# A change to a kernel

A Trainium2 kernel in raw Bass. Each change is traced through the code before it is run; then its result is given, and at the end why.

## The inputs

From the reference program:

~~~python
D_MODEL = 2048
BATCH = 1
SEQ = 256
DEPTH = 1
MEM_LEN = 256
EPS = 1e-6
POOL_WINDOWS = (2, 4, 8, 16)
POOL_GROUP_DIM = D_MODEL // 8
POOL_DIM = POOL_GROUP_DIM * len(POOL_WINDOWS)
HGRN_DK = 128
HGRN_DV = 128
HGRN_HEADS = D_MODEL // 256
HGRN_DIM = HGRN_HEADS * HGRN_DK
MIX_DIM = POOL_DIM + HGRN_DIM
IN_DIM = POOL_DIM + 4 * HGRN_DIM
CHUNK = 64
XATTN_HEADS = 4
XATTN_HEAD_DIM = D_MODEL // XATTN_HEADS
N_GROUPS = 4
EXPERTS_PER_GROUP = 4
N_EXPERTS = N_GROUPS * EXPERTS_PER_GROUP
TOP_K_INNER = 2
D_EXPERT = D_MODEL // 4
DEPTH_2 = 2
GRID_W = 64
D_MIX = D_MODEL
N_MIXERS = 4
D_GROUP = D_MIX // N_MIXERS
HEAD_DIM = 64
N_NA_HEADS = D_GROUP // HEAD_DIM
N_RET_HEADS = D_GROUP // HEAD_DIM
N_FFT_GROUPS = 4
FFT_GROUP_DIM = D_GROUP // N_FFT_GROUPS
NA_KH_MAX = 8
NA_KW = 16
RET_CHUNK = 128
CONV_WIDTH = 31
ROPE_BASE = 10000.0
N_IN_PIECES = 13
D_IN = N_IN_PIECES * D_GROUP
_drawn_inputs = setup_inputs
def setup_inputs(seed=0):
    out = dict(first_inputs(seed))
    for name, value in second_inputs(seed + 1).items():
        if name != "x":
            out[name + "_2"] = value
    return out
def setup_inputs(seed=0):
    import zlib
    import numpy as np
    out = dict(_drawn_inputs(seed))
    spreads = {}
    factors = {'norm_mix': 2.734,
     'pool_scale': 3.293,
     'hgrn_norm': 3.107,
     'norm_xattn': 4.638,
     'norm_mem': 8.0,
     'norm_ffn': 3.586,
     'norm_g_2': 8.0,
     'b_ada_2': 6.231,
     'na_rel_bias_2': 8.0,
     'conv_b_2': 8.0,
     'conv_ln_g_2': 8.0,
     'conv_ln_b_2': 8.0,
     'final_g_2': 5.522}
    for name, (base, spread) in spreads.items():
        noise = np.random.default_rng([zlib.crc32(name.encode()), seed]).standard_normal(out[name].shape)
        drawn = base * np.exp(spread * noise) if base else spread * noise
        out[name] = __import__('jax').numpy.asarray(drawn.astype(out[name].dtype))
    for name, factor in factors.items():
        out[name] = (out[name] * factor).astype(out[name].dtype)
    return out
~~~

## The kernel

This version passes the check below. Parts that the changes do not touch are left out, as marked.

~~~python
from contextlib import ExitStack
import numpy as np
import concourse.bass as bass
from concourse import mybir
F32 = mybir.dt.float32
F16 = mybir.dt.float16
I32 = mybir.dt.int32
ALU = mybir.AluOpType
ACT = mybir.ActivationFunctionType
AX = mybir.AxisListType
P = 128
T = 256
TT = T // P
D = 2048
KC = D // P
# ... lines 16 to 19 left out
ROOMS = RAW + 4
# ... lines 21 to 32 left out
D_EXP = 512
TILES = 4
SLOT = P // 2
SPARE = 3
PLACES = (TILES + 1) * P
ROWS_SORTED = (GROUPS + SPARE) * SLOT
HALF_EXP = D_EXP // 2
GATE_UP = 2 * PER_GROUP * 8
MOE_STEPS = GATE_UP + 4 * PER_GROUP * 2
LAYERS = 2
PIECES = 13
Z_ORDER = [10, 11, 2, 3, 4, 6, 7, 8, 0, 5, 12, 1, 9]
FFT_AFTER, PW_AFTER = 45, 48
Z_UNITS = (7, 8, 10, 11)
N_SUMS = LAYERS * 3
GRID_W, NA_KW, NA_KH = 64, 16, 8
REL_H, REL_W = 2 * NA_KH - 1, 2 * NA_KW - 1
TAPS = 31
TAPS_AT = {**{m: 4 for m in range(11, 20)}, 20: 6, 21: 3, 22: 5, 23: 6, 24: 3, 25: 5, 26: 6, 27: 3, 28: 3, 29: 6, 30: 2,
           31: 6, 32: 2, 33: 6, 34: 3, 35: 4, 36: 4, 37: 4, 38: 7}
DH = 64
NEG = -1.0e30
def constants():
    p, t = np.arange(P), np.arange(T)
    out = {"ident": np.eye(P)}
    ang = 2 * np.pi * np.outer(p, p) / P
    out["dft_ch"] = np.concatenate([np.cos(ang), np.sin(ang)], 1)
    ang = 2 * np.pi * (np.outer(t, t) % T) / T
    norm = 1.0 / np.sqrt(T * P)
    for name, m in (("dft_cos", np.cos(ang) * norm), ("dft_nsin", -np.sin(ang) * norm)):
        out[name] = m.reshape(TT, P, T).transpose(1, 0, 2).reshape(P, TT * T)
# ... lines 64 to 77 stand in the diff
    out["causal"] = (p[:, None] % SUB <= np.arange(SUB)[None, :]) * 1.0
    out["upper"] = (p[:, None] <= p[None, :]) * 1.0
    out["home"] = np.tile(SLOT * np.arange(GROUPS), (P, 1))
    out["spare"] = np.tile(np.repeat(np.arange(SPARE), GROUPS - 1), (P, 1))
    out["prio"] = np.tile(np.arange(4, 0, -1), (P, 1))
    out["pool_first"] = np.concatenate([np.tile(w / np.minimum(t[:max(POOL_WINDOWS)] + 1, w), (P, 1)) for w in POOL_WINDOWS], 1)
    out["pair"] = (p[:, None] // DH == p[None, :] // DH) * 1.0
    return {n: np.ascontiguousarray(v, dtype=np.float32) for n, v in out.items()}
ROWS = [("norm_mix", 16), ("pool_scale", 8), ("hgrn_lb_logits", 16), ("hgrn_norm", 1), ("norm_xattn", 16),
        ("norm_mem", 16), ("norm_ffn", 16), ("norm_final", 16), ("c_2", 16), ("norm_g_2", 32),
        ("b_ada_2", 96), ("conv_w_2", 248), ("conv_b_2", 8), ("conv_ln_g_2", 8), ("conv_ln_b_2", 8),
        ("final_g_2", 16)]
N_ROWS = sum(n for _, n in ROWS)
STREAM = [("w_in", 40, True), ("pool_w", 1, False), ("w_out", 16, True), ("wk", 16, True), ("wq", 16, True),
          ("wv", 16, True), ("wo", 16, True), ("moe", 2 * MOE_STEPS, True)]
for _l in range(LAYERS):
    STREAM += [(f"z{_l}", 52, True), (f"fft{_l}", 1, False), (f"pw{_l}", 1, False),
               (f"mix{_l}", 16, True)]
def places():
    out, b, s = {}, 0, 0
    for name, n, split in STREAM:
        out[name] = (b, s, n)
        b, s = b + n, s + n * split
    out["pool_w"] = (out["w_in"][0] + POOL_AFTER + 1, 0, 1)
    for l in range(LAYERS):
        b = out[f"z{l}"][0]
        out[f"fft{l}"] = (b + FFT_AFTER + 1, 0, 1)
        out[f"pw{l}"] = (b + PW_AFTER + 2, 0, 1)
    return out
def raw_rooms():
    (first, _, n), total = places()["moe"], sum(n for _, n, _ in STREAM)
    rooms, uses, last = [], [0] * ROOMS, [-1] * ROOMS
    for b in range(total):
# ... lines 111 to 115 left out
        uses[r], last[r] = uses[r] + 1, b
        rooms.append((r, uses[r]))
# ... lines 118 to 163 left out
def build(nc, A, table, const_at, columns, router, out):
    ctx = ExitStack()
    with ctx:
# ... lines 167 to 169 left out
        def S(name):
            if name not in sems:
                sems[name] = ctx.enter_context(nc.semaphore(name))
            return sems[name]
# ... lines 174 to 180 left out
        ada_mm, ada_mod = S("ada_mm"), S("ada_mod")
        bank_free = [S(f"bank_free{j}") for j in range(4)]
# ... lines 183 to 189 left out
        Z = sb("Z", [P, 52, T])
        Y = sb("Y", [P, KC, T])
# ... lines 192 to 197 left out
        Zf, Yf = Z[:, :, :].rearrange("p c t -> p (c t)"), Y[:, :, :].rearrange("p c t -> p (c t)")
# ... lines 199 to 212 left out
        xs_hi, xs_lo = (Zf[:, k * KC * ROWS_SORTED // 2:(k + 1) * KC * ROWS_SORTED // 2].bitcast(F16).rearrange("p (c n) -> p c n", n=ROWS_SORTED) for k in range(2))
        HID = Zf[:, 8192:8192 + TILES * D_EXP].rearrange("p (k n) -> p k n", n=D_EXP)
        y_hi, y_lo = (Zf[:, k * 1024:(k + 1) * 1024].bitcast(F16).rearrange("p (k n) -> p k n", n=512) for k in range(2))
        hid_at = [H[:, k * 1024:(k + 1) * 1024] for k in range(4)] + [Zf[:, c * T:c * T + 1024] for c in (28, 48)] + [Yf[:, k * 1024:(k + 1) * 1024] for k in range(2)]
        raw_at = [raw[:, r, :] for r in range(RAW)] + [w3, Yf[:, 0:BLK], Yf[:, BLK:2 * BLK], Zf[:, 40 * T:48 * T]]
        hid_t = [a[:, 0:2 * ROWS_SORTED].bitcast(F16).rearrange("p (c n) -> p c n", n=ROWS_SORTED) for a in hid_at]
        slot_index = w2[:, 0:PLACES]
        place = w2[:, PLACES:3 * PLACES].rearrange("p (a n) -> p a n", a=TT)
        place_h = Zf[:, 48 * T:48 * T + ROWS_SORTED].bitcast(F16).rearrange("p (a n) -> p a n", a=TT)
        ring_hi = [w0.bitcast(F16), w_hi[:, :, :].rearrange("p a n -> p (a n)")]
        ring_lo = [w1.bitcast(F16), w_lo[:, :, :].rearrange("p a n -> p (a n)")]
        PC = sb("PC", [P, N_ROWS])
        ones = sb("ones", [P, P])
        eps = sb("eps", [P, 1])
        one_h = sb("one_h", [P, 1], F16)
        ada_hi = sb("ada_hi", [P, ADA_N], F16)
        NS = sb("NS", [P, 3, T])
        ssum, nstd, rstd = NS[:, 0, :], NS[:, 1, :], NS[:, 2, :]
        RW = sb("RW", [P, KC, GROUPS + N_EXP])
        RT = sb("RT", [P, 224])
        OWNER = sb("OWNER", [P, SPARE], I32)
        PT = sb("PT", [P, TILES + 1, T], F16)
        MOD = sb("MOD", [P, LAYERS, 3 * KC])
        GAIN = sb("GAIN", [P, KC])
        LG = sb("LG", [P, 96])
        NAS = sb("NAS", [P, 32])
        CMB = sb("CMB", [P, TT * N_EXP])
        W2 = W[:, 0:BLK].bitcast(F16).rearrange("p (c t) -> p c t", t=T), W[:, BLK:2 * BLK].bitcast(F16).rearrange("p (c t) -> p c t", t=T)
        mh, ml = W2
        na_bias = W[:, 0:2 * BLK].rearrange("p (q h k) -> p q h k", q=TT, k=T)
        nv = w3[:, 1024:2048].rearrange("p (a n) -> p a n", a=TT)
# ... lines 244 to 250 stand in the diff
        HI_AT = {"ga": 0, "pt": KC, "t": KC + 3, "y": KC + 3 + 4 * TILES}
        LO_AT = {"ga": 0, "weight": KC, "t": KC + 1, "y": KC + 1 + 4 * TILES}
        SQ_AT = {"x": 0, "wo": 4, "two": 12, "mix0": 18, "mix1": 26}
        ADD_AT = {"x": 0, "wo": 2, "two": 8, "mix0": 12, "mix1": 18}
        r_all, r_first, r_diag = MB[:, 1, 0:T], MB[:, 2, 0:T], NS[:, 0, :]
        def width(k):
            return D_EXP if k < 3 else HALF_EXP
        def turned_at(k):
            return slice(k * P, min(k * P + P, ROWS_SORTED))
        def bank(b):
            return GB[:, b % 8, :] if b % 8 < 4 else MB[:, b % 8 - 4, :]
        def gate_bank(j, k):
            return bank(k)[:, 0:width(k)]
        def up_bank(j, k):
            return bank(4 + k)[:, 0:width(k)]
        def turned_bank(j, k):
            return bank(4 + k)[:, 0:width(k)]
        def out_bank(q, k):
            return bank(4 * (q % 2) + k)[:, 0:width(k)]
        def unsorted_bank(q, b):
            return bank(4 * (q % 2) + 2 + b)
        def gather_bank(c, low):
            return bank((5, 6, 7, 4)[2 * (c % 2) + low])[:, 0:ROWS_SORTED]
        def const(name, rows=P):
            at, n = const_at[name]
            return CT[0:rows, at:at + n]
        ident = const("ident")
        row_at, n = {}, 0
        for name, k in ROWS:
            row_at[name] = n
# ... lines 281 to 286 left out
        uses = bank_uses()
# ... lines 288 to 317 left out
        def rows_of_head(h):
            return slice(DH * (h % 2), DH * (h % 2) + DH)
        def nth(m, first, every, count=4):
            k = (m - first) // every
            return [k] if (m - first) % every == 0 and 0 <= k < count else []
        def where(ph, j):
            b, s, _ = at[ph]
            if ph in ("z0", "z1"):
                return b + j + (j > FFT_AFTER) + (j > PW_AFTER), s + j
            if ph == "w_in":
                return b + j + (j > POOL_AFTER), s + j
            return b + j, s + j
        def taken(eng, ph, j):
            r, n = rooms[where(ph, j)[0]]
# ... lines 332 to 337 left out
        def done(eng, ph, j, i=0):
            s = where(ph, j)[1]
            eng.wait_ge(block_done[s % SPL], s // SPL + 1 + 2 * i)
        def pieces_in(eng, k):
            for u in range(2):
                eng.wait_ge(bank_free[u], k)
        def evicted(eng, l, i):
            for u in range(2):
                eng.wait_ge(bank_free[u], uses[f"z{l}"][u] + i + 1)
        def read_out(eng, ph):
            for b in range(4):
                eng.wait_ge(bank_free[b], uses[ph][b])
# ... lines 350 to 360 left out
        def _(sp):
# ... lines 362 to 365 left out
            def load(ph, j, src):
                r, n = rooms[where(ph, j)[0]]
                if n > 1:
                    sp.wait_ge(raw_taken[r], n - 1)
                elif r == 4:
                    sp.wait_ge(ada_mod, 7)
# ... lines 372 to 439 left out
        def _(gp):
            gp.memset(ones[:, :], 1.0).then_inc(S("fills"), 1)
            gp.memset(eps[:, :], EPS).then_inc(S("fills"), 1)
            gp.memset(one_h[:, :], 1.0).then_inc(S("fills"), 1)
            gp.wait_ge(S("fills"), 3)
            gp.wait_ge(S("sq"), 4)
            gp.dma_start(RW[:, :, :].rearrange("p c n -> p (c n)"), router).then_inc(S("router_in"), 16)
            for k, name in enumerate(("ret_logit_fwd_2", "ret_logit_bwd_2")):
                gp.dma_start(LG[:, 16 * k:16 * k + 16], A[name].rearrange("a b -> (a b)").partition_broadcast(P)).then_inc(S("logits_in"), 16)
            gp.wait_ge(ada_mm, 1)
            gp.memset(w3, 0.0).then_inc(S("bd_zeros"), 1)
            u, sums_at = Z[:, 0:8, :], (Z[:, 24:32, :], Y[:, 0:8, :])
            fills = [3]
            def link(ins):
                ins.then_inc(S("fills"), 1)
                fills[0] += 1
            def trailing(k, c, e):
                src, dst = (u if k == 0 else sums_at[(k - 1) % 2]), sums_at[k % 2]
                d = 1 << k
                link(gp.tensor_copy(dst[:, c:e, 0:d], src[:, c:e, 0:d]))
                link(gp.tensor_tensor(dst[:, c:e, d:], src[:, c:e, d:], src[:, c:e, 0:T - d], ALU.add))
                gp.wait_ge(S("fills"), fills[0])
            def pooled(g):
                w, tr = POOL_WINDOWS[g], sums_at[g % 2][:, 2 * g:2 * g + 2, :]
                n = max(POOL_WINDOWS)
                link(gp.tensor_tensor(tr[:, :, 0:n], tr[:, :, 0:n], const("pool_first")[:, None, n * g:n * g + n].broadcast_to([P, 2, n]), ALU.mult))
                gp.wait_ge(S("fills"), fills[0])
                link(gp.tensor_scalar(tr, tr, 1.0 / w, None, ALU.mult))
                gp.wait_ge(S("fills"), fills[0])
                gp.tensor_tensor(Y[:, 2 * g:2 * g + 2, :], tr, u[:, 2 * g:2 * g + 2, :], ALU.subtract).then_inc(S("pooled"), 1)
            gp.wait_ge(S("consts"), 16)
            pieces_in(gp, 7)
            trailing(0, 0, 4)
            gp.wait_ge(S("q_inter"), 1)
            pooled(0)
            trailing(1, 2, 4)
            pooled(1)
            pieces_in(gp, 8)
            for k in range(3):
                trailing(k, 4, 8)
            pooled(2)
            trailing(3, 6, 8)
            pooled(3)
            gp.wait_ge(S("mix_lo"), 4)
            gp.dma_start(Yf, A["mem"]).then_inc(S("mem_in"), 16)
            gp.wait_ge(ada_used[1], 7 * ADA_STEPS // 2)
            gp.dma_start(slot_index, A["slot_index"]).then_inc(S("index_in"), 16)
# ... lines 487 to 492 stand in the diff
                b, s = where(ph, j)
                r, n = rooms[b]
                act.wait_ge(raw_full[r], 16 * n)
                if ph == "moe":
                    act.wait_ge(block_done[s % SPL], s // SPL - 1)
                    if j < 2:
                        act.wait_ge(S("x_o"), 2 * X_HEADS)
                    w = ring_hi[j // 2 % 2][:, j % 2 * BLK:j % 2 * BLK + BLK]
                else:
                    act.wait_ge(block_done[s % SPL], s // SPL + 2 * i)
                    w = w_hi[:, s % SPL, :]
                act.activation(w, raw_at[r], ACT.Copy, scale=W_SCALE).then_inc(hi_done, 1)
                if (ph, j) in parts_due:
                    ada_high(parts_due[ph, j])
            def ada_high(u):
                for k in range(2):
                    act.wait_ge(ada_used[k], (u + 1) * ADA_STEPS // 2)
                if u:
                    act.wait_ge(ada_mm, u)
                act.activation(ada_hi[:, :], ada_sums(u), ACT.Copy).then_inc(S("ada_hi"), 1)
            def root(n):
                act.wait_ge(S("norm_var"), n)
                act.activation(nstd, ssum, ACT.Sqrt).then_inc(S("norm_std"), 1)
            def token_root(n, var=r_var, root_at=r_root):
                act.wait_ge(S("norm_var"), n)
                act.activation(root_at, var, ACT.Sqrt).then_inc(S("norm_std"), 1)
            def normed_hi(base, src, ph, shift=None):
                for q in range(8):
                    act.wait_ge(S("norm_h"), base + q + 1)
                    if shift is None:
                        ins = act.activation(xh[:, 2 * q:2 * q + 2, :], src[:, 2 * q:2 * q + 2, :], ACT.Copy)
# ... lines 524 to 543 left out
            Y1 = Y[:, 8:16, :].rearrange("p h t -> p (h t)")
            def evict_in(i, u):
                done(act, "w_in", piece_end("w_in", i, u))
                c = 4 * IN_ORDER[i] + 2 * u
                if c // 8 == 3:
                    act.activation(v_in[:, :, T * (c - 24) // 2:T * (c - 24) // 2 + T], GB[:, u, :].rearrange("p (a n) -> p a n", a=TT),
                                   ACT.Copy, scale=INV).then_inc(bank_free[u], 1)
                    return
                f = ACT.Sigmoid if c // 8 == 2 else ACT.Silu if c // 8 in (1, 4) else ACT.Copy
                act.activation(Z[:, c:c + 2, :], GB[:, u, :].rearrange("p (c t) -> p c t", t=T), f, scale=INV).then_inc(bank_free[u], 1)
# ... lines 554 to 577 left out
            def exp_running():
                act.activation(Y[:, 0:8, :].rearrange("p h t -> p (h t)"), w1, ACT.Exp).then_inc(S("exp_a"), 1)
# ... lines 580 to 618 left out
            def hgrn_hi(g):
                act.wait_ge(S("hgrn_y"), g - 1)
                act.activation(zh[:, 4 * g:4 * g + 4, :], Y[:, 4 * g:4 * g + 4, :], ACT.Copy).then_inc(S("mix_hi"), 1)
# ... lines 622 to 690 left out
            for m in range(2, 16):
                split("w_out", m)
                if 8 <= m < 12:
                    if m == 8:
                        done(act, "w_in", 39)
                    parts(1, m - 8, xh, Y)
                if m == 15:
                    for b in range(2):
                        act.wait_ge(bank_free[b], uses["w_out"][b] + 3)
                    act.activation(Zn[:, 0:12, :], XT[:, 0:12, :], ACT.Square).then_inc(S("early_sq"), 1)
            for m in range(16):
# ... lines 702 to 711 left out
                if m >= 12:
                    parts(2, m - 12, qh, Y)
# ... lines 714 to 748 left out
            def pair_squares(p, ph="wo"):
                act.wait_ge(bank_free[p % 2], uses[ph][p % 2] + p // 2 + 1)
# ... lines 751 to 861 left out
            for l in range(LAYERS):
                normed_hi(16 + 8 * l, Y, f"z{l}", shift=lambda c: MOD[:, l, c:c + 1])
                ph = f"z{l}"
                def evict(i, u):
                    done(act, ph, piece_end(ph, i, u))
                    n = Z_ORDER[i]
                    if n in (4, 8):
                        if l and n == 4 and u == 0:
                            act.wait_ge(ada_mm, 10)
                        act.activation((nv, rv)[n // 8][:, :, u * T:u * T + T], GB[:, u, :].rearrange("p (a n) -> p a n", a=TT),
                                       ACT.Copy, scale=INV).then_inc(bank_free[u], 1)
                        return
                    f = ACT.Sigmoid if n == 11 else ACT.Silu if n in (1, 5, 9, 12) else ACT.Copy
                    act.activation(Z[:, 4 * n + 2 * u:4 * n + 2 * u + 2, :], GB[:, u, :].rearrange("p (c t) -> p c t", t=T),
                                   f, scale=INV).then_inc(bank_free[u], 1)
# ... lines 877 to 894 left out
                def decay_back(c):
                    if c == 0:
                        act.wait_ge(S("tap"), 4 * TAPS * l + 4)
                    if c == 3:
                        act.wait_ge(S("ret_pv"), 4 * l + 1)
                    for k in range(2):
                        h = 2 * c + k
                        act.activation(decays(c)[:, k, :], const("behind"), ACT.Copy, scale=LG[:, 16 + 8 * l + h:17 + 8 * l + h]).then_inc(S("decay_e"), 1)
# ... lines 903 to 930 left out
                def ret_root():
                    act.wait_ge(S("ret_ms"), l + 1)
                    act.activation(Z[:, 24:28, :], MB[:, 0:2, :].rearrange("p b (a k) -> p (b a) k", k=T), ACT.Ln, bias=eps[:, :],
                                   scale=1.0 / DH).then_inc(S("ret_std"), 1)
                    act.wait_ge(S("ret_std"), 2 * l + 1)
                    act.activation(Z[:, 24:28, :], Z[:, 24:28, :], ACT.Exp, scale=-0.5).then_inc(S("ret_std"), 1)
                def mixed_hi(n, c, e):
                    act.wait_ge(S("mixed"), 5 * l + n)
                    act.activation(mh[:, c:e, :], Y[:, c:e, :], ACT.Copy).then_inc(S("mix_hi"), 1)
# ... lines 940 to 1001 left out
        def _(dve):
            steps = [0]
            def link(ins, wait=True):
                steps[0] += 1
                ins.then_inc(S("dve_step"), 1)
                if wait:
                    dve.wait_ge(S("dve_step"), steps[0])
# ... lines 1009 to 1021 left out
            def ada_add(u):
                dve.wait_ge(ada_mm, u + 1)
                mod = MOD[:, u // 6, u % 6 * 8:u % 6 * 8 + 8]
                if u % 6 < 4:
                    dve.tensor_tensor(mod, ada_bank(u), col("b_ada_2", 8 * u, 8), ALU.add).then_inc(ada_mod, 1)
                    return
                link(dve.tensor_tensor(mod, ada_bank(u), col("b_ada_2", 8 * u, 8), ALU.add))
                dve.tensor_scalar(mod, mod, INV, None, ALU.mult).then_inc(ada_mod, 1)
            adds = {("w_in", 22): 0, ("wk", 10): 1, ("wq", 9): 2, ("wv", 3): 3, ("wv", 13): 4, ("wo", 8): 5,
                    ("z0", 20): 7, ("z0", 33): 8, ("mix0", 14): 9, ("z1", 20): 10, ("z1", 33): 11}
            def split(ph, j, i=0):
                b, s = where(ph, j)
# ... lines 1034 to 1130 left out
            Y1 = Y[:, 8:16, :].rearrange("p h t -> p (h t)")
# ... lines 1132 to 1178 left out
            YA = Y[:, 0:8, :].rearrange("p h t -> p (h t)")
# ... lines 1180 to 1203 left out
            def masked(t):
# ... lines 1205 to 1208 left out
                causal = const("causal")
                for c in range(4):
                    for half in range(2):
                        r = slice(SUB * c, SUB * c + HALF + half * HALF)
                        s = slice(half * HALF, half * HALF + HALF)
                        at_ = slice(SUB * c + half * HALF, SUB * c + half * HALF + HALF)
# ... lines 1215 to 1256 left out
            def hgrn_gate(g):
                pieces_in(dve, 10)
                dve.scalar_tensor_tensor(Y[:, 4 * g:4 * g + 4, :], Z[:, 24 + 4 * g:28 + 4 * g, :], col("hgrn_norm"), chunks(w2)[:, 4 * g - 8:4 * g - 4, :],
                                         ALU.mult, ALU.mult).then_inc(S("hgrn_y"), 1)
            def hgrn_lo(g):
                dve.wait_ge(S("mix_hi"), g + 1)
                dve.tensor_tensor(zl[:, 4 * g:4 * g + 4, :], Y[:, 4 * g:4 * g + 4, :], zh[:, 4 * g:4 * g + 4, :], ALU.subtract).then_inc(S("mix_lo"), 1)
            def memory_sum(k):
                dve.wait_ge(S("norm_sq"), k + 1)
                for n in (4, 2):
                    link(dve.tensor_tensor(Y[:, 8:8 + n, :], Y[:, 8:8 + n, :], Y[:, 8 + n:8 + 2 * n, :], ALU.add))
                dve.tensor_tensor(NS[:, k, :], Y[:, 8, :], Y[:, 9, :], ALU.add).then_inc(S("norm_sum"), 1)
# ... lines 1269 to 1327 left out
            def evict_x(i, u, ph="w_out"):
                done(dve, ph, piece_end(ph, i, u))
                x = XT[:, 4 * i + 2 * u:4 * i + 2 * u + 2, :]
                dve.scalar_tensor_tensor(x, GB[:, u, :].rearrange("p (c t) -> p c t", t=T), INV, x, ALU.mult, ALU.add).then_inc(bank_free[u], 1)
# ... lines 1332 to 1345 left out
            def evict_low(ph, i, u):
                dve.wait_ge(S("ev_hi"), 8 * ("wk", "wq", "wv").index(ph) + 2 * i + u + 1)
                hi, src = x_part(ph, i, u, 0)
                dve.scalar_tensor_tensor(x_part(ph, i, u, 1)[0], src, INV, hi, ALU.mult, ALU.subtract).then_inc(bank_free[u], 1)
# ... lines 1350 to 1364 left out
            for m in range(2, 16):
# ... lines 1366 to 1374 left out
                if 6 <= m < 10:
                    apply(1, m - 6, Y, lambda c: col("norm_mem", c), Y)
                if 11 <= m < 15:
                    lows(1, m - 11, xl, xh, Y)
            for m in range(16):
# ... lines 1380 to 1395 left out
                if 10 <= m < 14:
                    apply(2, m - 10, XT, lambda c: col("norm_xattn", c), Y)
                if m >= 13:
                    lows(2, m - 13, ql, qh, Y)
            for m in range(16):
# ... lines 1401 to 1404 left out
                if m == 0:
                    lows(2, 3, ql, qh, Y)
# ... lines 1407 to 1440 left out
            dve.wait_ge(bank_free[1], uses["wo"][1] + 4)
# ... lines 1442 to 1456 left out
            prio = const("prio")[:, None, :].broadcast_to([P, 2, 4])
# ... lines 1458 to 1477 left out
            link(dve.tensor_tensor(count, gsel, const("home")[:, None, :].broadcast_to([P, 2, 4]), ALU.mult))
# ... lines 1479 to 1494 left out
            link(dve.scalar_tensor_tensor(far, later, float(SLOT), const("home"), ALU.mult, ALU.subtract))
# ... lines 1496 to 1504 left out
            spare = const("spare").rearrange("p (j g) -> p j g", j=SPARE)
# ... lines 1506 to 1564 left out
            for n in range(MOE_STEPS):
                f, last = n // 8, n % 8 == 7
                for part in range(2):
# ... lines 1568 to 1595 left out
                    if n == 6 and part == 1:
                        dve.wait_ge(ada_mod, 6)
# ... lines 1598 to 1625 left out
            normed_parts(2, 16, XT, lambda c: GAIN[:, c:c + 1], Y, "z0", shift=lambda c: MOD[:, 0, c:c + 1])
# ... lines 1627 to 1633 left out
            for l in range(LAYERS):
                if l:
                    normed_parts(4, 24, XT, lambda c: GAIN[:, c:c + 1], Y, "z1", shift=lambda c: MOD[:, 1, c:c + 1])
                ph = f"z{l}"
                n_taps = 4 * TAPS * l
                tapped = [0]
                def gated_input():
                    evicted(dve, l, 1)
                    pad = TAPS // 2
# ... lines 1643 to 1645 left out
                    for c in range(4):
                        dve.tensor_scalar(ca[:, c, :], CU[:, c, 0:T], col("conv_w_2", l * TAPS * 4 + c), col("conv_b_2", 4 * l + c),
                                          ALU.mult, ALU.add).then_inc(S("tap"), 1)
                def taps(n):
                    for k in range(4 + tapped[0], 4 + tapped[0] + n):
                        c = k % 4
                        dve.wait_ge(S("tap"), n_taps + k - 3)
                        dve.scalar_tensor_tensor(ca[:, c, :], CU[:, c, k // 4:k // 4 + T], col("conv_w_2", l * TAPS * 4 + k), ca[:, c, :],
                                                 ALU.mult, ALU.add).then_inc(S("tap"), 1)
                    tapped[0] += n
                    if tapped[0] == 4 * (TAPS - 1):
                        dve.wait_ge(S("tap"), n_taps + 4 * TAPS)
                        dve.sem_inc(S("conv_a"), 1)
                def na_max(c):
                    if c == 0:
                        dve.wait_ge(S("bias_in"), 16 * (l + 1))
                    if c >= 2:
                        dve.wait_ge(S("na_ptr"), 8 * l + 2 * c - 2)
                    for h in (2 * c, 2 * c + 1):
                        dve.wait_ge(S("na_sc"), 8 * l + h + 1)
                        link(dve.scalar_tensor_tensor(na_p(h), MB[:, h % 2, :].rearrange("p (a k) -> p a k", k=T), -(DH ** -0.5), na_bias[:, :, h, :],
                                                      ALU.mult, ALU.subtract))
                        dve.tensor_reduce(NAS[:, 4 * (h % 4):4 * (h % 4) + 2], na_p(h), AX.X, ALU.min).then_inc(S("na_max"), 1)
                def na_inverse(c):
                    for h in (2 * c, 2 * c + 1):
                        dve.wait_ge(S("na_exp"), 16 * l + 2 * h + 2)
                        r = NAS[:, 4 * (h % 4) + 2:4 * (h % 4) + 4]
                        dve.reciprocal(r, r).then_inc(S("na_p"), 1)
                def na_copy(c):
                    dve.wait_ge(S("na_o"), 4 * l + c + 1)
                    dve.tensor_copy(Z[:, 8 + c, :], GB[:, 3, 0:T]).then_inc(S("na_y"), 1)
# ... lines 1677 to 1686 stand in the diff
                        dve.wait_ge(S("decay_e"), 8 * l + h + 1)
                        dve.scalar_tensor_tensor(decays(c)[:, k, :], const("ahead"), LG[:, 8 * l + h:8 * l + h + 1], decays(c)[:, k, :],
                                                 ALU.mult, ALU.add).then_inc(S("decay_d"), 1)
                def ret_weights(c):
                    dve.wait_ge(S("decay"), 4 * l + c + 1)
                    dve.wait_ge(S("ret_sc"), 8 * l + 2 * c + 2)
                    dve.scalar_tensor_tensor(decays(c), MB[:, 0:2, :], DH ** -0.5, decays(c), ALU.mult, ALU.mult).then_inc(S("ret_p"), 1)
                def ret_copy(c):
                    dve.wait_ge(S("ret_pv"), 4 * l + c + 1)
                    dve.tensor_copy(Z[:, 28 + c, :], GB[:, 3, 0:T]).then_inc(S("ret_o"), 1)
                def conv_centre():
                    dve.wait_ge(S("conv_act"), 2 * l + 1)
                    dve.tensor_tensor(ca, ca, ssum[:, None, :].broadcast_to([P, 4, T]), ALU.subtract).then_inc(S("conv_dve"), 1)
                def conv_norm():
                    dve.wait_ge(S("conv_act"), 2 * l + 2)
                    dve.wait_ge(S("conv_dve"), 5 * l + 1)
                    link(dve.reciprocal(rstd, nstd))
                    link(dve.tensor_tensor(ca, ca, rstd[:, None, :].broadcast_to([P, 4, T]), ALU.mult))
                    for c in range(4):
                        dve.tensor_scalar(ca[:, c, :], ca[:, c, :], col("conv_ln_g_2", 4 * l + c), col("conv_ln_b_2", 4 * l + c), ALU.mult, ALU.add).then_inc(S("conv_dve"), 1)
                def na_gate():
                    evicted(dve, l, 9)
                    dve.wait_ge(S("na_y"), 4 * l + 4)
                    dve.tensor_tensor(Y[:, 4:8, :], Z[:, 8:12, :], Z[:, 20:24, :], ALU.mult).then_inc(S("mixed"), 1)
                def ret_variance():
                    dve.wait_ge(S("ret_std"), 2 * l + 1)
                    link(dve.tensor_scalar(Z[:, 40:44, :], MB[:, 0:2, :].rearrange("p b (a k) -> p (b a) k", k=T), 1.0 / DH, EPS, ALU.mult, ALU.add))
                def ret_newton():
                    dve.wait_ge(S("ret_std"), 2 * l + 2)
                    newton(Z[:, 24:28, :], Z[:, 16:20, :], Z[:, 40:44, :])
                def ret_norm():
                    dve.wait_ge(S("ret_o"), 4 * l + 4)
                    link(dve.tensor_tensor(Z[:, 28:32, :], Z[:, 28:32, :], Z[:, 24:28, :], ALU.mult))
                def conv_gate():
                    evicted(dve, l, 10)
                    dve.wait_ge(S("small_mm"), 2 * l + 2)
                    dve.tensor_tensor(ca, GB[:, 2:4, :].rearrange("p b (a k) -> p (b a) k", k=T), Z[:, 48:52, :], ALU.mult).then_inc(S("mixed"), 1)
                def fft_gate():
                    evicted(dve, l, 11)
                    dve.wait_ge(S("small_mm"), 2 * l + 1)
                    dve.tensor_tensor(Y[:, 0:4, :], MB[:, 2:4, :].rearrange("p b (a k) -> p (b a) k", k=T), Z[:, 4:8, :], ALU.mult).then_inc(S("mixed"), 1)
                def ret_gate(u):
                    dve.wait_ge(bank_free[u], uses[ph][u] + PIECES)
                    dve.tensor_tensor(Y[:, 8 + 2 * u:10 + 2 * u, :], Z[:, 28 + 2 * u:30 + 2 * u, :], Z[:, 36 + 2 * u:38 + 2 * u, :], ALU.mult).then_inc(S("mixed"), 1)
                def mixed_lo(n, c, e):
                    dve.wait_ge(S("mix_hi"), 4 + 5 * l + n)
                    dve.tensor_tensor(ml[:, c:e, :], Y[:, c:e, :], mh[:, c:e, :], ALU.subtract).then_inc(S("mix_lo"), 1)
# ... lines 1734 to 1782 left out
                if l:
                    dve.wait_ge(ada_mod, 12)
                mix, gate = f"mix{l}", MOD[:, l, 2 * KC:]
                def evict_gated(i, u):
# ... lines 1787 to 1790 left out
                    ins.then_inc(bank_free[u], 1)
                for m in range(2, 16):
# ... lines 1793 to 1799 left out
                    if l == 0 and m == 14:
                        dve.wait_ge(ada_mod, 10)
# ... lines 1802 to 1818 left out
        def _(pe):
            def product(ph, j, b, k0, start, stop, groups=None, x=(xh, xl), rows=False, between=None):
# ... lines 1821 to 1825 left out
                for ks, wait in groups:
# ... lines 1827 to 1830 left out
                    for n in range(2):
                        o = GB[:, b, n * T:n * T + T]
                        half = slice(n * P, n * P + P)
                        for k in ks:
                            end = stop and ks is groups[-1][0] and k == ks[-1]
                            for x_part, w_part in ((x[0], hi), (x[1], hi), (x[0], lo)):
                                a, m = (x_part[:, k0 + k, half], w_part[:, k, :]) if rows else (w_part[:, k, half], x_part[:, k0 + k, :])
# ... lines 1838 to 1840 left out
            def block(ph, m, x=(xh, xl), ready=None, rows=False, between=None, late=(0, 1, 2, 3)):
                s = where(ph, m)[1]
                taken(pe, ph, m)
                u, k = (m % 2, m // 2) if m < 4 and ph in K_MAJOR else (m % 4 // 2, m % 2)
                if k == 0:
                    pe.wait_ge(bank_free[u], uses[ph][u] + m // 4)
# ... lines 1847 to 1857 left out
            def ada_columns(u):
                pe.wait_ge(S("ada_lo"), u + 1)
                if u:
                    pe.wait_ge(ada_mod, u)
# ... lines 1862 to 1895 left out
            Y1 = Y[:, 8:16, :].rearrange("p h t -> p (h t)")
# ... lines 1897 to 1922 left out
            def cross_pairs(t):
                pe.wait_ge(S("rescaled"), 2)
                pe.wait_ge(ada_mod, 1)
# ... lines 1926 to 1945 left out
            def mean_squares(a):
# ... lines 1947 to 1949 left out
                else:
                    pe.wait_ge(ada_mod, 1)
# ... lines 1952 to 1955 left out
            def pool_map(k):
# ... lines 1957 to 1964 left out
                for g in (2 * k, 2 * k + 1):
                    for n in range(2):
                        for c in (2 * g, 2 * g + 1):
                            ins = pe.matmul(GB[:, 2 + g % 2, n * T:n * T + T], pw[:, c, n * P:n * P + P], Y[:, c, :],
# ... lines 1969 to 2000 left out
            def x_scores(h):
                for b in range(2):
                    pe.wait_ge(bank_free[b], uses["wq"][b] + h + 1)
# ... lines 2004 to 2019 left out
            def x_out(h, b):
                pe.wait_ge(bank_free[b], uses["wv"][b] + h + 1)
# ... lines 2022 to 2063 left out
            def pair(p):
# ... lines 2065 to 2067 left out
                pe.wait_ge(bank_free[p % 2], uses["wo"][p % 2] + p // 2 + 1)
# ... lines 2069 to 2100 left out
            pe.matmul(counted[:, 0:4], const("upper"), gsel[:, 0:4], start=True, stop=True, skip_group_check=True)
            pe.matmul(counted[:, 4:8], const("upper"), gsel[:, 4:8], start=False, stop=False, skip_group_check=True)
# ... lines 2103 to 2185 left out
            pe.wait_ge(ada_mod, 7)
# ... lines 2187 to 2239 left out
            spare(8, GB[:, 3, 0:P])
            for l in range(LAYERS):
                ph = f"z{l}"
                def na_scores(c):
                    if c == 0:
                        evicted(pe, l, 3)
                    else:
                        pe.wait_ge(S("na_max"), 8 * l + 2 * c)
                    for a in range(TT):
                        for h in (2 * c, 2 * c + 1):
                            ins = pe.matmul(MB[:, h % 2, a * T:a * T + T], Z[rows_of_head(h), 8 + c, a * P:a * P + P], Z[rows_of_head(h), 12 + c, :],
                                            start=a == 0, stop=True, skip_group_check=True)
                            if a == TT - 1:
                                ins.then_inc(S("na_sc"), 1)
                def na_turn(c):
                    if c:
                        pe.wait_ge(S("na_pt"), 8 * l + 2 * c)
                    for h in (2 * c, 2 * c + 1):
                        pe.wait_ge(S("na_scaled"), 16 * l + 2 * h + 2)
                        for k in range(TT):
                            for a in range(TT):
                                ins = pe.transpose(MB[:, 2 + h % 2, k * T + a * P:k * T + a * P + P], na_p(h)[:, a, k * P:k * P + P], ident)
                        ins.then_inc(S("na_ptr"), 1)
                def na_out(c):
                    pe.wait_ge(S("na_pt"), 8 * l + 2 * c + 2)
                    if c == 0:
                        evicted(pe, l, 4)
                    if c:
                        pe.wait_ge(S("na_y"), 4 * l + c)
                    for k in range(TT):
                        for h in (2 * c, 2 * c + 1):
# ... lines 2271 to 2283 stand in the diff
                        pe.wait_ge(S("na_max"), 8 * l + 8)
                        pe.wait_ge(ada_mod, 9 + 3 * l)
                    else:
                        pe.wait_ge(S("ret_p"), 4 * l + c)
                    for a in range(TT):
                        for h in (2 * c, 2 * c + 1):
                            ins = pe.matmul(MB[:, h % 2, a * T:a * T + T], Z[rows_of_head(h), 28 + c, a * P:a * P + P], Z[rows_of_head(h), 24 + c, :],
                                            start=a == 0, stop=True, skip_group_check=True)
                            if a == TT - 1:
                                ins.then_inc(S("ret_sc"), 1)
                def ret_out(c):
                    pe.wait_ge(S("ret_p"), 4 * l + c + 1)
                    if c == 0:
                        evicted(pe, l, 7)
                        pe.wait_ge(S("na_y"), 4 * l + 4)
                    else:
                        pe.wait_ge(S("ret_o"), 4 * l + c)
                    for k in range(TT):
                        for h in (2 * c, 2 * c + 1):
                            ins = pe.matmul(GB[rows_of_head(h), 3, 0:T], rv[:, k, h * DH:h * DH + DH], decays(c)[:, h % 2, k * T:k * T + T], start=k == 0, stop=k == 1,
                                            skip_group_check=True)
                    ins.then_inc(S("ret_pv"), 1)
                def ret_square_sum():
                    pe.wait_ge(S("squared"), 2 * l + 2)
                    pe.wait_ge(S("ret_p"), 4 * l + 4)
                    for b in range(2):
                        ins = pe.matmul(MB[:, b, :], const("pair"), Z[:, 24 + 2 * b:26 + 2 * b, :].rearrange("p c t -> p (c t)"), start=True, stop=True)
                    ins.then_inc(S("ret_ms"), 1)
                def fft_channels(a):
                    if a == 0:
                        evicted(pe, l, 8)
# ... lines 2315 to 2317 left out
                    for g in range(4):
                        ins = pe.matmul(MB[:, 2 + g // 2, g % 2 * T:g % 2 * T + T], Z[:, g, a * P:a * P + P], const("dft_ch"),
# ... lines 2320 to 2322 left out
                def fft_tokens():
                    fa = w2.rearrange("p (a g n) -> p a g n", a=TT, g=4)
                    dcos = const("dft_cos").rearrange("p (a t) -> p a t", t=T)
                    dsin = const("dft_nsin").rearrange("p (a t) -> p a t", t=T)
# ... lines 2327 to 2330 left out
                                ins = pe.matmul(MB[:, 2 + g // 2, g % 2 * T:g % 2 * T + T], fa[:, a, g, k * P:k * P + P], w[:, a, :],
                                                start=g % 2 == 0 and a == 0 and k == 0, stop=a == 1 and k == 1, skip_group_check=True)
                        if g % 2:
                            ins.then_inc(S("fft_mm"), 1)
                def conv_sum(k, src, o):
                    if k == 0:
                        pe.wait_ge(S("conv_a"), l + 1)
                        pe.wait_ge(S("rotated"), 4 * l + 4)
                    else:
                        pe.wait_ge(S("squared"), 2 * l + 1)
                        pe.wait_ge(S("conv_act"), 2 * l + 1)
                    for c in range(4):
                        ins = pe.matmul(o, ones[:, :], src[:, c, :], start=c == 0, stop=c == 3)
                    ins.then_inc(S("conv_pe"), 1)
                def small(name, x, banks):
                    b = where(name, 0)[0]
                    r, n_use = rooms[b]
                    pe.wait_ge(raw_full[r], 16 * n_use)
                    w = raw_at[r].rearrange("p (c n) -> p c n", n=512)
                    for n in range(4):
                        for k in range(4):
                            ins = pe.matmul(banks[:, n // 2, n % 2 * T:n % 2 * T + T], w[:, k, n * P:n * P + P], x[:, k, :],
                                            start=n % 2 == 0 and k == 0, stop=k == 3, skip_group_check=True)
                    ins.then_inc(raw_taken[r], 1)
                    pe.wait_ge(raw_taken[r], n_use)
                    pe.sem_inc(S("small_mm"), 1)
                for m in range(4 * PIECES):
                    if l == 0 and m == 3:
                        spread_root(3, r_first)
                    if m == 17:
                        ada_columns(7 + 3 * l)
# ... lines 2362 to 2369 stand in the diff
                        na_turn(c)
                    for c in nth(m, 24, 3):
                        na_out(c)
                    if m == 40:
                        conv_sum(0, ca, GB[:, 2, 0:T])
                    if m == 43:
                        conv_sum(1, csq, GB[:, 2, T:2 * T])
                    for a in nth(m, 38, 2, TT):
                        fft_channels(a)
                    if m == 42:
                        fft_tokens()
                    for c in nth(m, 34, 2):
                        ret_scores(c)
                    for c in nth(m, 36, 2):
                        ret_out(c)
                    if m == 45:
                        ret_square_sum()
                        pe.wait_ge(S("fft_act"), 6 * l + 6)
                        small(f"fft{l}", Z[:, 0:4, :], MB[:, 2:4, :])
                    if m == 47:
                        pe.wait_ge(S("ret_o"), 4 * l + 4)
                        pe.wait_ge(S("conv_s"), l + 1)
                        small(f"pw{l}", ca, GB[:, 2:4, :])
                    block(ph, m, ready=("norm_lo", *range(17 + 8 * l, 25 + 8 * l)), rows=Z_ORDER[m // 4] in (4, 8))
                for m in range(16):
                    if l == 0 and m == 13:
                        ada_columns(9)
                    block(f"mix{l}", m, W2, ("mix_lo", 7 + 5 * l, 5 + 5 * l, 9 + 5 * l, 6 + 5 * l), late=(1, 0, 3, 2))
                pair_sum(f"mix{l}", 0)
                pair_sum(f"mix{l}", 1).then_inc(S("norm_ms"), 1)
                spare(5, GB[:, 3, 0:P])
# ... lines 2401 to 2408 left out
def blocks_of(w):
    lead, n = w.shape[:-2], w.shape[-1] // T
    return np.moveaxis(w.reshape(*lead, 2, 8, P, n, T), -2, -5).swapaxes(-3, -2).reshape(*lead, n, 2, P, BLK)
def rows_of(w):
    return w.reshape(*w.shape[:-2], -1, P, w.shape[-1]).swapaxes(-3, -2).reshape(*w.shape[:-2], P, -1)
def window_bias(w):
    t = np.arange(T)
    row, column = t // GRID_W, t % GRID_W
    start = np.clip(column - NA_KW // 2, 0, GRID_W - NA_KW)[:, None]
    inside = (column[None, :] >= start) & (column[None, :] < start + NA_KW)
    r = row[None, :] - row[:, None] + NA_KH - 1
    c = np.clip(column[None, :] - column[:, None] + NA_KW - 1, 0, REL_W - 1)
    w = np.where(inside, w[:, :, r, c], np.float32(NEG))
# ... lines 2422 to 2446 left out
def lay_out(inputs, nc):
    tables = constants()
    arrays, A, const_at, at = {}, {}, {}, 0
    given = dict(zip(INPUTS, (np.asarray(inputs[n]) for n in INPUTS)))
    arrays["columns"] = np.ascontiguousarray(np.concatenate([given.pop(n).reshape(-1, P).T for n, _ in ROWS], 1))
    arrays["router"] = rows_of(np.concatenate([given.pop("router_group")[0], given.pop("router_expert")[0]], 1))
    for name in given:
        arrays[name] = np.ascontiguousarray(laid_out(name, given[name]))
# ... lines 2455 to 2458 left out
    arrays["table"] = np.concatenate(list(tables.values()), 1)
    slots = np.array([4, 0, 5, 1, 6, 2, 3, 7, 7, 3])
    arrays["slot_index"] = np.tile((slots[:, None] * SLOT + np.arange(SLOT)).reshape(-1).astype(np.float32), (P, 1))
# ... lines 2462 to 2468 left out
def kernel(**inputs):
# ... lines 2470 to 2474 left out
    y = np.asarray(r.results[0]["out"]).reshape(4, P, 4, T).swapaxes(1, 2).reshape(D, T)
    return np.ascontiguousarray(y.T).reshape(1, T, D)
~~~

## The check

Each version is built for the chip and then run in the instruction-level simulator with its race detector on. The run must end, and the outputs must be finite and agree with the reference within bounds. A version can fail by a data race, a semaphore race, a deadlock, NaN or inf, wrong values, a read of memory that it has not written, or a refusal by the build. The simulator fills memory that was never written with NaN and refuses most reads of bytes that still belong to an earlier tile. The race detector takes semaphore waits and drains, with what follows from them, as order. Queue order serves between TensorE's matmuls and transposes, except in the row-tile case below; on another engine it does not order a compute instruction's write after an earlier compute instruction's read, whatever the distance. It also counts as data races, when nothing orders them, two engines on one PSUM bank and 32-partition quadrant, reads included; two matmuls from different row tiles of one tiling mode into one bank and quadrant; and two Pool instructions in which different Q7 cores both read or both write the same 16 partitions, the cores being counted from each operand's start partition. A wait on an engine's compute instruction covers its earlier compute instructions. Most reads of SBUF or PSUM bytes last written under another tensor's name are refused, padding included.

## Change 1, to the kernel above

~~~diff
--- before.py
+++ after.py
@@ -64,14 +64,7 @@
     half = DH // 2
     inv = (np.float32(10000.0) ** (-np.arange(half, dtype=np.float32) / np.float32(half))).astype(np.float32)
     rope = (t.astype(np.float32)[None, :] * inv[p % half][:, None]).astype(np.float32)
-    out["rope_cos"], out["rope_sin"] = np.cos(rope), np.sin(rope)
-    rot = np.zeros((P, P))
-    for m in range(P):
-        if m % DH < half:
-            rot[m + half, m] = -1.0
-        else:
-            rot[m - half, m] = 1.0
-    out["rot"] = rot
+    out["rope_cos"], out["rope_sin"] = np.cos(rope), np.sin(rope) * np.where(p % DH < half, -1.0, 1.0)[:, None]
     d = t[None, :] - t[:, None]
     for name, m in (("ahead", np.maximum(d, 0)), ("behind", np.maximum(-d, 0))):
         out[name] = m.reshape(TT, P, T).transpose(1, 0, 2).reshape(P, TT * T)
@@ -244,7 +237,7 @@
         rv = Zf[:, 44 * T:48 * T].rearrange("p (a n) -> p a n", a=TT)
         CU = Y[:, :, :].rearrange("p c t -> p (c t)")[:, 0:4 * (T + TAPS - 1)].rearrange("p (c t) -> p c t", c=4)
         ca, csq = Y[:, 12:16, :], Y[:, 8:12, :]
-        RO = Y[:, 5:7, :]
+        RO = [Y[:, 5 + 2 * k:7 + 2 * k, :] for k in range(3)]
         GB = ctx.enter_context(nc.psum_tensor("GB", [P, 4, 512], F32))
         MB = ctx.enter_context(nc.psum_tensor("MB", [P, 4, 512], F32))
         MM_AT = {"ga": 0, "pt": KC, "tr": KC + 4, "un": KC + 4 + 4 * TILES}
@@ -487,6 +480,18 @@
             for l in range(LAYERS):
                 gp.wait_ge(S("un_add"), 8) if l == 0 else gp.wait_ge(S("norm_ms"), 5)
                 gp.dma_start(W[:, 0:2 * BLK], A["na_rel_bias_2"][l]).then_inc(S("bias_in"), 16)
+                for j in range(4):
+                    for u in range(j % 2 + 1):
+                        gp.wait_ge(bank_free[u], uses[f"z{l}"][u] + 6 + j // 2)
+                    if j == 0:
+                        gp.wait_ge(S("tap"), 4 * TAPS * l + 4)
+                    if j == 3:
+                        gp.wait_ge(S("rotated"), 4 * l + 1)
+                    if l or j:
+                        gp.wait_ge(S("rot"), 64 * (4 * l + j))
+                    for d in range(0, P, DH // 2):
+                        s = d ^ DH // 2
+                        gp.dma_start(RO[j % 3][d:d + DH // 2], Z[s:s + DH // 2, 24 + 2 * j:26 + 2 * j, :]).then_inc(S("rot"), 16)
         @block.scalar
         def _(act):
             def split(ph, j, i=0):
@@ -1677,10 +1682,11 @@
                 cos, sin = (const(name)[:, None, :].broadcast_to([P, 2, T]) for name in ("rope_cos", "rope_sin"))
                 def rotary(j):
                     x = Z[:, 24 + 2 * j:26 + 2 * j, :]
-                    dve.wait_ge(S("rot"), 4 * l + j + 1)
-                    link(dve.tensor_tensor(RO, GB[:, 2, :].rearrange("p (c t) -> p c t", t=T), sin, ALU.mult))
+                    dve.wait_ge(S("rot"), 64 * (4 * l + j + 1))
+                    ro = RO[j % 3]
+                    link(dve.tensor_tensor(ro, ro, sin, ALU.mult))
                     link(dve.tensor_tensor(x, x, cos, ALU.mult))
-                    dve.tensor_tensor(x, x, RO, ALU.add).then_inc(S("rotated"), 1)
+                    dve.tensor_tensor(x, x, ro, ALU.add).then_inc(S("rotated"), 1)
                 def decay_sum(c):
                     for k in range(2):
                         h = 2 * c + k
@@ -2271,13 +2277,6 @@
                             ins = pe.matmul(GB[rows_of_head(h), 3, 0:T], nv[:, k, h * DH:h * DH + DH], na_pt(h)[:, k, :], start=k == 0, stop=k == 1,
                                             skip_group_check=True)
                     ins.then_inc(S("na_o"), 1)
-                def rotate(j):
-                    evicted(pe, l, 5 + j // 2)
-                    if j == 0:
-                        pe.wait_ge(ada_mod, 8 + 3 * l)
-                    else:
-                        pe.wait_ge(S("rotated"), 4 * l + j)
-                    pe.matmul(GB[:, 2, :], const("rot"), Z[:, 24 + 2 * j:26 + 2 * j, :].rearrange("p c t -> p (c t)"), start=True, stop=True).then_inc(S("rot"), 1)
                 def ret_scores(c):
                     if c == 0:
                         pe.wait_ge(S("rotated"), 4 * l + 4)
@@ -2362,8 +2361,6 @@
                     if m == 32:
                         pe.wait_ge(S("na_max"), 8 * l + 8)
                         ada_columns(8 + 3 * l)
-                    for j in nth(m, 27, 2):
-                        rotate(j)
                     for c in nth(m, 20, 3):
                         na_scores(c)
                     for c in nth(m, 23, 3):
~~~

### Trace

1. Hunks in order.
 - Constants: `rope_sin` gets a sign per partition and the `rot` matrix goes, so the table has 128 fewer columns.
 - `RO` goes from one view `Y[:, 5:7, :]` to three: `Y[:, 5:7]`, `Y[:, 7:9]`, `Y[:, 9:11]`.
 - Pool: per layer, four trips of four 32-partition DMAs from `Z[24:32]` to `RO`. They wait on `bank_free`, `tap`, `rotated` and `rot`, and add 16 each to `rot`.
 - Vector: `rotary` waits for 64 per trip and multiplies `ro` by `sin` in place.
 - Tensor: `rotate` and its calls go, with its waits `evicted(pe, l, 5 + j // 2)`, `ada_mod` 8+3l and `rotated` 4l+j, and its write of `GB[:, 2]`.

2. Arithmetic. The old matmul gave out[m] = sum over k of rot[k,m]·x[k]. For m % 64 < 32 that is -x[m+32], else +x[m-32]. In `s = d ^ DH // 2` the division binds first, so s = d ^ 32. The pairs are d=0 from 32, 32 from 0, 64 from 96, and 96 from 64. The minus sign for p % 64 < 32 now sits in `rope_sin`, as a [128,1] factor on [128,256]. The product swapped·sin is the same as before, and this closes.

3. Shapes. `RO[j % 3][d:d + DH // 2]` is [32,2,256] and `Z[s:s + DH // 2, 24 + 2 * j:26 + 2 * j, :]` is [32,2,256], both F32. The partition range is dim 0, as the Trainium skill (SBUF page) requires, and the rows inside a partition are contiguous. There is no cast and no transpose, so a DMA from the Pool queue is legal. The Vector operands all start at partition 0 of SBUF.

4. Are the sources written in time? `evict` writes chunks 4n+2u and 4n+2u+1 and adds to `bank_free[u]`. `Z_ORDER[5]` is 6 and `Z_ORDER[6]` is 7.
 - j=0: chunks 24:26 are n=6, u=0. The wait is `bank_free[0]` at uses+6, which is the eviction of index 5.
 - j=1: chunks 26:28, both banks at uses+6.
 - j=2: chunks 28:30, `bank_free[0]` at uses+7, index 6.
 - j=3: chunks 30:32, both at uses+7.
 The helper `evicted` uses `uses + i + 1`, and with i=5 or 6 the numbers agree. Layer 1 uses `uses["z1"]`, again the same. Closed.

5. Count on `rot`. Each trip adds 4·16 = 64. At l=0, j=0 nothing is waited for; j=1 waits 64, j=3 waits 192; l=1, j=0 waits 256 and j=3 waits 448. Could a later DMA fill up an earlier wait, as the DMA page of the Trainium skill warns for a shared semaphore? No later group is issued before the full count of the one before. Within a group the wait needs all 64, so no proper subset meets it. The Vector side waits 64(4l+j+1): 64, 128, ..., 512, exactly the group ends.

6. Reuse of `RO`. Trip 3 reuses `RO[0]`, which trip 0's final add reads. That add increments `rotated` to 4l+1, and Pool has `if j == 3: gp.wait_ge(S("rotated"), 4 * l + 1)`. Trips 1 and 2 use fresh slots. At l=1, trips 0 to 2 follow `tap` ≥ 124+4, an increment of a Vector instruction after all of layer 0's rotaries. Closed.

7. Does `RO` overlap anything live in Y? `CU` is 4·286 = 1144 floats, ending at chunk 4.47; `ca` is 12:16. `csq` is 8:12 and overlaps `RO[1]` and `RO[2]`. `csq` feeds `conv_sum(1, ...)`, which waits `squared`. Its values come after the centring, which waits `conv_act`. The chain starts at `conv_sum(0, ...)`, which waits `rotated` 4l+4, so it follows every read of `RO`. The lines that square into `csq` are left out, but centred input requires this chain.

8. Do the first DMAs overwrite normalised input still being read? Y is read by Scalar in `normed_hi` and by Vector in the low parts, which wait on the high ones. `tap` 4l·31+4 belongs to Vector instructions issued after those parts, and a wait covers earlier ones. The Scalar reads are therefore ordered too. Trips 1 to 3 follow trip 0 on the same queue after its wait.

9. Later writers of 5:11 on Vector in the same layer are `na_gate` (4:8) and `ret_gate` (8:12). A write after an earlier read on Vector needs a wait. For slots 1 and 2, trip 3's `link` waits come after their reads. For slot 0 in trip 3, later Vector waits such as `ret_sc` follow `ret_scores(0)`, which waited on `rotated` 4l+4. Closed.

10. Inside `rotary`, `link(ro * sin)` and `link(x * cos)` each wait on `dve_step`, and then the add reads both. The in-place write of `x` follows the DMA's read of `x`, because `rot` counts that DMA's completion. Slots 1 and 2 are first written by a DMA, so no unwritten bytes are read.

11. Hidden buffers: `decays(c)`, `na_p` and `na_pt` are defined on left-out lines. Could one lie in Y[7:11]? `decays(0)` waits for `tap` 4, which also fits Z[40:44] after the gated input has read it. `decays(3)` waits for `ret_pv` 4l+1, so there are three buffers of four chunks. Z[16:20], Z[32:36] and Z[40:44] stay unused by evictions, since n=4 and n=8 go to `nv` and `rv`. This fits but is not shown, so a small doubt remains.

12. Lost waits on Tensor. `rotate(0)` waited `ada_mod` 8+3l. `ada_columns(8 + 3 * l)` at m=32 itself has `pe.wait_ge(ada_mod, u)`, the same number. The next printed write of `GB[:, 2]` is `conv_sum(0)` at m=40, after `ret_scores(0)` has waited `ada_mod` 9+3l. The order of Tensor after the evictions of indices 5 and 6 returns through `rotated` 4l+4 (eviction, Pool wait, DMA, `rot`, rotary) before `ret_scores(0)` reads Z[24:32]. Closed.

13. Deadlock? Vector's `rotary(0)` used to need Tensor at m=27. It now needs the eviction of index 5, u=0, which ends by block 23. Trip 2 needs index 6 (blocks 24 to 27), where it needed Tensor at m=31 before. Trip 3 needs rotary 0, earlier in Vector's order. Each dependency is weaker than before. Pool reaches the trips after `un_add` 8, as the bias did. Layer 1's bias waits behind layer 0's trips, but it waited on `norm_ms` 5 anyway, which comes later. No cycle appears.

14. Weighing. Values, counts and slots agree. The riskiest new access is trip 3's DMA into `RO[0]`, closed by the `rotated` 4l+1 wait, with the wider use of Y[7:11] beside `csq` next, closed by `conv_sum(0)`'s wait on `rotated` 4l+4. The remaining doubt is the placement of the buffers in step 11. The forecast is a pass.

Verdict before the run: it passes the check (chance of passing: 86 in 100).

### Result

The version passed the check. It also gave the right result on a Trainium2 chip.

## Why change 1 passed

A near version failed with a semaphore race:

~~~text
SemaphoreRace: DVE (I-6037) waits for semaphore $158 rot >= 64, which can be met by Pool (I-1424) (incremented it to 16), Pool (I-1425) (incremented it to 32), Pool (I-1426) (incremented it to 48), Pool (I-1427) (incremented it to 64) and also by Pool (I-1435) (incremented it to 144), Pool (I-1436) (incremented it to 160), Pool (I-1437) (incremented it to 176), Pool (I-1438) (incremented it to 192): on hardware the wait may pass after either.
~~~

From that version to this one:

~~~diff
--- before.py
+++ after.py
@@ -488,4 +488,6 @@
                     if j == 3:
                         gp.wait_ge(S("rotated"), 4 * l + 1)
+                    if l or j:
+                        gp.wait_ge(S("rot"), 64 * (4 * l + j))
                     for d in range(0, P, DH // 2):
                         s = d ^ DH // 2
~~~

The weakest place is the shared semaphore `rot`. Each trip issues four DMAs of 16, and `rotary` waits for `64 * (4 * l + j + 1)`, so reaching the count must mean that this trip's four have landed. The Trainium skill's DMA page says that several engines each post part of a DMA's count and finish independently. With two DMAs in flight on one semaphore, a later one's early increments can fill an earlier one's wait.

`gp.wait_ge(S("rot"), 64 * (4 * l + j))`, guarded by `if l or j:`, keeps it right. No trip is issued before the full count of all earlier ones, and inside a trip 64 needs all four DMAs.

The near version differs only by those two lines. Its message says that the wait for `rot >= 64` can be met by I-1424 to I-1427 (16 to 64) and also by I-1435 to I-1438 (144 to 192). The second set is trip j=2, since 128 + 64 = 192. Nothing there ordered it after trip 0's completion or after that wait. On a chip `rotary(0)` could then read an `RO[0]` that had only partly landed; not run.

Reuse of `RO[0]` in trip 3 is held separately by `gp.wait_ge(S("rotated"), 4 * l + 1)`, also in the near version.

The trace in hindsight. The forecast was right, and step 5 decided it: it counted `rot` and found that no later group is issued early. Step 11 is false in "Z[16:20], Z[32:36] and Z[40:44] stay unused by evictions": `Z_ORDER[0]` is 10, and `evict` writes `Z[:, 4 * n + 2 * u:...]`, so Z[40:44] is written. Step 13 is loose in "Each dependency is weaker than before": trip 0 now has a wait for `tap` at `4 * TAPS * l + 4`, which `rotate` did not have, though its dropped `ada_mod` wait covered that count. Step 11 guessed at `decays`, defined on left-out lines, and step 7 rested on the unprinted squaring into `csq`. The pass shows no clash with either in the checked run and no cycle.

To carry over. When an engine's result is replaced by several DMAs that share one semaphore, check that each group is issued only after the full count of the group before it, or after the consumer's wait for that count, besides checking when the destination slot is reused.
